# A change to a kernel

A Trainium2 kernel in raw Bass. Each change is traced through the code before it is run; then its result is given, and at the end why.

## The inputs

From the reference program:

~~~python
D_MODEL = 1024
BATCH = 1
SEQ = 512
DEPTH = 2
DEC_BATCH = 8
DEC_SEQ = 16
PAST_LEN = 128
CHUNK = 64
Q_BLOCK = 128
N_EVEN = (DEPTH + 1) // 2
N_ODD = DEPTH // 2
D_FF = ((8 * D_MODEL // 3 + 127) // 128) * 128
EPS = 1e-6
NEG_INF = -1e30
LRU_W = D_MODEL // 2
LRU_BLOCKS = 8
LRU_BLOCK = LRU_W // LRU_BLOCKS
LRU_C = 8.0
CONV_W = 4
FOX_HEADS = 8
FOX_DH = (D_MODEL // 2) // FOX_HEADS
FOX_W = FOX_HEADS * FOX_DH
EVEN_MIX_W = LRU_W + FOX_W
EVEN_PROJ = 2 * LRU_W + 3 * FOX_W + FOX_HEADS
DIFF_HEADS = 8
DIFF_DH = D_MODEL // (2 * DIFF_HEADS)
DIFF_W = DIFF_HEADS * 2 * DIFF_DH
ROT_DIM = DIFF_DH // 4
ROPE_THETA = 500000.0
kernel_name = 'streaming_hybrid_rglru_fox_diffattn_step'
_drawn_inputs = setup_inputs
def setup_inputs(seed: int = 0) -> dict:
    key = jax.random.key(seed)
    ks = jax.random.split(key, 24)
    nrm = jax.random.normal
    f32 = jnp.float32
    u = jax.random.uniform(ks[18], (N_EVEN, LRU_W), f32, 0.9, 0.999)
    s = u ** (1.0 / LRU_C)
    return {
        'x_prompt': nrm(ks[0], (BATCH, SEQ, D_MODEL), f32),
        'x_sample': nrm(ks[1], (DEC_BATCH, DEC_SEQ, D_MODEL), f32),
        'cache_fox_k': nrm(ks[2], (N_EVEN, DEC_BATCH, PAST_LEN, FOX_HEADS, FOX_DH), f32),
        'cache_fox_v': nrm(ks[3], (N_EVEN, DEC_BATCH, PAST_LEN, FOX_HEADS, FOX_DH), f32),
        'cache_fox_logf': jax.nn.log_sigmoid(2.0 + 0.5 * nrm(ks[4], (N_EVEN, DEC_BATCH, PAST_LEN, FOX_HEADS), f32)),
        'state_lru_h': 0.5 * nrm(ks[5], (N_EVEN, DEC_BATCH, LRU_W), f32),
        'state_lru_conv': nrm(ks[6], (N_EVEN, DEC_BATCH, CONV_W - 1, LRU_W), f32),
        'cache_diff_k': nrm(ks[7], (N_ODD, DEC_BATCH, PAST_LEN, DIFF_HEADS, 2 * DIFF_DH), f32),
        'cache_diff_v': nrm(ks[8], (N_ODD, DEC_BATCH, PAST_LEN, DIFF_HEADS, 2 * DIFF_DH), f32),
        'norm_g': 1.0 + 0.05 * nrm(ks[9], (DEPTH, 6, D_MODEL), f32),
        'w_ffn_in': nrm(ks[10], (DEPTH, 2, D_MODEL, 2 * D_FF), f32) * D_MODEL ** -0.5,
        'w_ffn_out': nrm(ks[11], (DEPTH, 2, D_FF, D_MODEL), f32) * D_FF ** -0.5,
        'w_in_even': nrm(ks[12], (N_EVEN, D_MODEL, EVEN_PROJ), f32) * D_MODEL ** -0.5,
        'b_fox_f': 2.0 + 0.5 * nrm(ks[13], (N_EVEN, FOX_HEADS), f32),
        'lru_conv_w': nrm(ks[14], (N_EVEN, CONV_W, LRU_W), f32) * CONV_W ** -0.5,
        'lru_conv_b': 0.01 * nrm(ks[15], (N_EVEN, LRU_W), f32),
        'lru_w_gates': nrm(ks[16], (N_EVEN, LRU_BLOCKS, LRU_BLOCK, 2 * LRU_BLOCK), f32) * LRU_BLOCK ** -0.5,
        'lru_b_gates': 0.01 * nrm(ks[17], (N_EVEN, LRU_BLOCKS, 2 * LRU_BLOCK), f32),
        'lru_lambda': jnp.log(s) - jnp.log1p(-s),
        'w_out_even': nrm(ks[19], (N_EVEN, EVEN_MIX_W, D_MODEL), f32) * EVEN_MIX_W ** -0.5,
        'w_in_odd': nrm(ks[20], (N_ODD, D_MODEL, 3 * DIFF_W), f32) * D_MODEL ** -0.5,
        'diff_lambda': 0.1 * nrm(ks[21], (N_ODD, 4, DIFF_DH), f32),
        'diff_subln_g': 1.0 + 0.05 * nrm(ks[22], (N_ODD, 2 * DIFF_DH), f32),
        'w_out_odd': nrm(ks[23], (N_ODD, DIFF_W, D_MODEL), f32) * DIFF_W ** -0.5,
    }
def setup_inputs(seed=0):
    import zlib
    import numpy as np
    out = dict(_drawn_inputs(seed))
    spreads = {}
    factors = {'lru_b_gates': 8.0}
    for name, (base, spread) in spreads.items():
        noise = np.random.default_rng([zlib.crc32(name.encode()), seed]).standard_normal(out[name].shape)
        drawn = base * np.exp(spread * noise) if base else spread * noise
        out[name] = jnp.asarray(drawn.astype(out[name].dtype))
    for name, factor in factors.items():
        out[name] = (out[name] * factor).astype(out[name].dtype)
    return out
~~~

## The kernel

This version passes the check below. Parts that the changes do not touch are left out, as marked.

~~~python
from contextlib import ExitStack
import concourse.bass as bass
from concourse import mybir
F32 = mybir.dt.float32
F32R = mybir.dt.float32r
ACT = mybir.ActivationFunctionType
ALU = mybir.AluOpType
AX = mybir.AxisListType
P = 128
EPS = 1e-6
D = 1024
KD = D // P
# ... lines 13 to 15 left out
TOK = SEQ + NS * TS
NT = TOK // P
NP = SEQ // P
FF = 2816
KF = FF // P
HALVES = [(0, 384), (384, 256)]
# ... lines 22 to 25 left out
DH = 64
# ... lines 27 to 33 left out
BW = 512
SLOT = D + HALVES[0][1]
# ... lines 36 to 42 left out
UNITS = {}
# ... lines 44 to 47 left out
    UNITS[_name] = _at
# ... lines 49 to 56 left out
RAW = {}
_last, _count = {}, [0] * 6
_order, _first = [0, 1, 2, 3], 0
for _u in range(_at):
    _f = ffn_of(_u)
    if _f is None:
        if _u and ffn_of(_u - 1) is not None:
            _order, _first = [RAW[_u - _i][0] for _i in (6, 5, 2, 1)], _u
        _b = _order[(_u - _first) % 4]
    else:
        _b = (_u - UNITS["A%d" % _f]) % 6
        _b = _b if _b > 3 else _order[(UNITS["A%d" % _f] - _first + (0, 2, 1, 3)[_b]) % 4]
    _count[_b] += 1
    RAW[_u] = (_b, _count[_b], _last.get(_b))
    _last[_b] = _u
RESULT = [(slot_no(UNITS[_n]), KD if _n[1] == "O" else KF) for _n in ("B0", "EO", "B1", "B2", "OO", "B3")]
MIX = {UNITS[_n] + _i for _n in ("EO", "OO") for _i in range(2 * KD)}
# ... lines 74 to 87 stand in the diff
XOF = {"P1": "B11", "P2": "B21", "P3": "B22", "P4": "T4", "P5": "T1", "P6": "T2", "P7": "T3"}
CHUNKS = {"EG": 0}
XT = {"pre0": 0, "pre1": 5, "yE": 10, "pre2": 15, "pre3": 20, "pre4": 25, "yO": 30, "pre5": 35}
# ... lines 91 to 97 left out
def build_trunk(nc, a, o):
    ctx = ExitStack()
    with ctx:
        top = [16512]
        def at_byte(name, size, shape, dt=F32, back=0):
            t = nc.alloc_sbuf_tensor_at(name, shape, dt, offset=top[0] - back)
            top[0] += size
            return t
        def sem(name):
# ... lines 107 to 112 stand in the diff
        x = at_byte("x", 4 * NT * D, [P, NT, D])
        raw = at_byte("raw", 16 * D, [P, 4, D])
# ... lines 115 to 120 stand in the diff
        w_apart = at_byte("w_apart", 0, [P, 4 * D], F32R, back=4 * (3 * NT * D - APART_AT))
        scratch = at_byte("scratch", 4 * D, [P, D])
        con = at_byte("con", 4 * C_ALL, [P, C_ALL])
        par = at_byte("par", 4 * CL * R_ALL, [P, CL, R_ALL])
        small = at_byte("small", 4 * 512, [P, 512])
        wf = at_byte("wf", 4 * KD * 2 * NH, [P, KD, 2 * NH], F32R)
# ... lines 127 to 139 left out
        xs = view(arena, 0, KD, TOK)
        p1_c = [view(scratch, HT * i, HT) for i in range(2)]
        u2_c = [view(scratch, 2 * HT, HT), view(arena, KF * TOK, HT)]
# ... lines 143 to 152 stand in the diff
            else:
                size = BW if n == BW else D if u in MIX else SLOT
                at0, t = u % 2 * 2 * size, w_all
# ... lines 156 to 172 left out
        hi_done = sem("hi_done")
# ... lines 174 to 176 left out
        op_hi, op_lo, prod_mm = sem("op_hi"), sem("op_lo"), sem("prod_mm")
        s1_done, s2_done, s3_done, s4_done = sem("s1_done"), sem("s2_done"), sem("s3_done"), sem("s4_done")
        p1_done, u2_done, u3_done = sem("p1_done"), sem("u2_done"), sem("u3_done")
        c11_done, c12_done, c22_done = sem("c11_done"), sem("c12_done"), sem("c22_done")
        silu1_done, silu2_done = sem("silu1_done"), sem("silu2_done")
        hid1_done, hid2_done = sem("hid1_done"), sem("hid2_done")
        xb_hi_done, xb_lo_done, t_add = sem("xb_hi_done"), sem("xb_lo_done"), sem("t_add")
# ... lines 184 to 194 left out
        xt_hi, xt_lo = sem("xt_hi"), sem("xt_lo")
# ... lines 196 to 273 left out
            return ps[:, b, at:at + n]
        def pair_bank(c, which, half, w):
            return bank(4 * (c % 2) + 2 * half + which, w)
# ... lines 277 to 289 stand in the diff
            dst = buf[:, 0:src.shape[-1]] if len(src.shape) == 2 else buf.rearrange("p (k n) -> p k n", n=P)
            sp.dma_start(dst, src).then_inc(raw_in[b], 16)
        def sp_pairs(sp, name, w, stride, pairs):
# ... lines 293 to 296 left out
            if name[0] == "A":
# ... lines 298 to 311 left out
        def sp_rows(sp, u0, w, blocks, rows, width=BW):
# ... lines 313 to 357 left out
        def _(sp):
# ... lines 359 to 377 left out
        def raw_wait(eng, u, it):
            b, count, _ = RAW[u]
            eng.wait_ge(raw_in[b], 16 * count + (0 if it is None else 16 * it))
# ... lines 381 to 390 left out
        def dve_lo(dve, u, it, n):
            v = slot_no(u)
            dve.wait_ge(hi_done, v + 1 if it is None else (v + 1) + 4 * it)
            hi, lo = w_slot(u, it, n)
# ... lines 395 to 399 left out
        def act_hi_b(act, u, it, k, g, free=True):
            act_hi(act, u, it, D, free)
            hi, _ = w_slot(u, it, D + HALVES[g][1])
            nc.scalar.activation(hi[:, D:], at_chunk(k, it, g), ACT.Copy).then_inc(hi_done, 1)
        def dve_lo_b(dve, u, it, k, g):
            dve_lo(dve, u, it, D)
            hi, lo = w_slot(u, it, D + HALVES[g][1])
            nc.vector.tensor_tensor(lo[:, D:], at_chunk(k, it, g), hi[:, D:].bitcast(F32),
                                    ALU.subtract).then_inc(lo_done, 1)
# ... lines 409 to 424 left out
        def act_hi_late(act, u0, k):
# ... lines 426 to 429 left out
            wh, _, hh, _ = late_slot(u0, k)
            nc.scalar.activation(wh, late_raw(u), ACT.Copy)
            nc.scalar.activation(hh, at_chunk(k, None, 1), ACT.Copy).then_inc(hi_done, 1)
        def dve_lo_late(dve, u0, k):
            u = u0 + k
            dve.wait_ge(hi_done, slot_no(u) + 1)
            wh, wl, hh, hl_ = late_slot(u0, k)
            nc.vector.tensor_tensor(wl, late_raw(u), wh.bitcast(F32), ALU.subtract)
            nc.vector.tensor_tensor(hl_, at_chunk(k, None, 1), hh.bitcast(F32), ALU.subtract).then_inc(lo_done, 1)
        def reg(base, it, per):
            return base if it is None else base + it * per
        def half_ready(eng, u0, c0, c, it, which, half):
            if half == 0:
                eng.wait_ge(a_mm, reg(2 * (c0 + c) + which + 1, it, 4))
            else:
                eng.wait_ge(used, reg(slot_no(u0) + 2 * c + which + 1, it, 4))
        def pair_raw(f, j, which):
            return raw_buf(RAW[UNITS["A%d" % f] + 2 * j + which][0])
        def pair_wait(eng, f, j, which):
            raw_wait(eng, UNITS["A%d" % f] + 2 * j + which, None)
        def operand_raw(f, name, j):
            half = {"P1": 0, "P5": 0, "P4": 1, "P6": 0, "P2": 1, "P3": 1, "P7": 0}[name]
            which = 1 if name in ("P4", "P5", "P6") else 0
            return pair_raw(f, j, which)[:, half * HK * P:(half + 1) * HK * P]
        def act_operand(act, f, i):
            name, j = SEQUENCE[i]
            summed = {"P7": s3_done, "P5": s1_done, "P6": s2_done, "P3": s4_done}.get(name)
            if summed is not None:
# ... lines 458 to 503 stand in the diff
            return NPROD * f + PLACE[name, j] + 1
        def act_after(act, f, i):
            name, j = SEQUENCE[i]
            g, (b1, b2, b5) = KF * f + j, pair_banks(j)
            if name == "P1":
                act.wait_ge(prod_mm, done_of(f, "P1", j))
                if g >= 2:
                    act.wait_ge(hid1_done, g - 1)
                nc.scalar.activation(p1_c[j % 2], bank(b1, HT), ACT.Copy).then_inc(p1_done, 1)
            elif name == "P6":
                act.wait_ge(prod_mm, done_of(f, "P6", j))
                if g >= 2:
                    act.wait_ge(hid2_done, g - 1)
                nc.scalar.activation(u2_c[j % 2], bank(b1, HT), ACT.Copy).then_inc(u2_done, 1)
            elif name == "P7":
                act.wait_ge(prod_mm, done_of(f, "P7", j))
                if g >= 2:
                    act.wait_ge(hid2_done, g - 1)
                nc.scalar.activation(u3_c[j % 2], bank(b1, HT), ACT.Copy).then_inc(u3_done, 1)
# ... lines 523 to 531 left out
        def dve_after(dve, f, i):
# ... lines 533 to 535 left out
            if name == "P2":
                dve.wait_ge(p1_done, g + 1)
                dve.wait_ge(prod_mm, done_of(f, "P2", j))
                nc.vector.tensor_tensor(p1, p1, bank(b2, HT), ALU.add).then_inc(c11_done, 1)
            elif name == "P7":
                dve.wait_ge(u3_done, g + 1)
                nc.vector.tensor_tensor(u3, u3, bank(b5, HT), ALU.add).then_inc(c22_done, 1)
            elif name == "P4":
                dve.wait_ge(silu1_done, g + 1)
                dve.wait_ge(prod_mm, done_of(f, "P4", j))
                nc.vector.tensor_tensor(hid[:, j, 0:HT], p1, bank(b1, HT), ALU.mult).then_inc(hid1_done, 1)
            elif name == "P3":
                dve.wait_ge(u2_done, g + 1)
                dve.wait_ge(prod_mm, done_of(f, "P3", j))
                nc.vector.tensor_tensor(u2, u2, bank(b5, HT), ALU.add).then_inc(c12_done, 1)
        def dve_up(dve, f, i):
            name, j = SEQUENCE[i]
            g = KF * f + j
            if name == "P3":
                dve.wait_ge(silu2_done, g + 1)
                dve.wait_ge(c22_done, g + 1)
# ... lines 557 to 628 stand in the diff
                    act_xb(act, f, X_FRONT[i])
                if 0 <= i - RING < NPROD and i - RING != THIRD[0]:
# ... lines 631 to 637 stand in the diff
                if i == NPROD + 2:
                    act.wait_ge(prod_mm, NPROD * (f + 1) - 2)
                    act.wait_ge(hid1_done, KF * f + 1)
                    act.wait_ge(hid2_done, KF * f + 1)
                    act_hi_b(act, b0, None, 0, 0, free=False)
                if 0 <= i - RING - 2 < NPROD and i - RING - 2 not in (THIRD[1], LAST_P2):
                    act_silu(act, f, i - RING - 2)
                if i == THIRD_LATE + 3:
                    act_silu(act, f, THIRD[1])
            act.wait_ge(prod_mm, NPROD * (f + 1))
# ... lines 648 to 660 left out
            act_norm_rest(act, p, nxt)
        def dve_ffn(dve, f, p, nxt):
            b0 = UNITS["B%d" % f]
# ... lines 664 to 677 stand in the diff
                    dve_after(dve, f, THIRD[1])
                if i == NPROD + 2:
                    dve.wait_ge(hid1_done, KF * f + 1)
                    dve.wait_ge(hid2_done, KF * f + 1)
                    dve_lo_b(dve, b0, None, 0, 0)
                if 0 <= i - RING - 3 < NPROD:
                    dve_up(dve, f, i - RING - 3)
# ... lines 685 to 692 left out
                dve_lo_b(dve, b0 + k, None, k, 0)
            for k in range(KF):
# ... lines 695 to 700 stand in the diff
            if meanwhile:
# ... lines 702 to 717 stand in the diff
                    pe.wait_ge(c11_done, g - 1)
                if name == "P5" and j == 2:
                    pe.wait_ge(c11_done, g - 1)
                if name == "P5" and j >= 3 or (name, j) == ("P2", 4):
                    pe.wait_ge(c12_done, g - 1)
                if name == "P6":
                    pe.wait_ge(p1_done, g + 1)
                if name == "P7":
                    pe.wait_ge(u2_done, g + 1)
                if name == "P4":
                    pe.wait_ge(u3_done, g + 1)
                if name == "P3":
                    pe.wait_ge(c22_done, g + 1)
# ... lines 731 to 749 stand in the diff
                        nc.tensor.matmul(dst, wh, xl[:, k, :], start=False, stop=False, skip_group_check=True)
                        mm = nc.tensor.matmul(dst, wh, xh[:, k, :], start=False, stop=(k == HK - 1), skip_group_check=True)
                mm.then_inc(prod_mm, 1)
        def pe_pairs(pe, name, p, chunks):
            u0, c0 = UNITS[name], CHUNKS[name]
            def product(c, it, which, half):
# ... lines 756 to 759 left out
                if which == 0 and (it is not None or c0 + c >= 2):
                    pe.wait_ge(h_done, reg(2 * (c0 + c - 2) + half + 1, it, 4))
                dst = pair_bank(c, which, half, w)
                hi, lo = w_slot(u, it, D)
                for k in range(KD):
                    wh, wl = hi[:, k * P:(k + 1) * P], lo[:, k * P:(k + 1) * P]
                    xh, xl = xT_hi[:, k, at0:at0 + w], xT_lo[:, k, at0:at0 + w]
                    nc.tensor.matmul(dst, wl, xh, start=(k == 0), stop=False)
# ... lines 768 to 789 left out
        def pe_row_unit(pe, u, it, k, lhs, tiles, start, stop, before=None, done=None):
            pe.wait_ge(lo_done, reg(slot_no(u) + 1, it, 2))
            wh, wl = w_slot(u, it, D)
            for t in tiles:
                if before:
                    before(t)
                xh, xl = lhs(u, it, k, t)
# ... lines 797 to 804 left out
        def pe_last_units(pe, u, k, operands):
            pe.wait_ge(lo_done, slot_no(u) + 2)
            for t in TILES[1]:
                for n in range(2):
                    dst = bank(M_BANK[t] + n)
                    for j in range(2):
                        wh, wl, xh, xl = operands(k + j, t, n)
# ... lines 812 to 818 left out
        def slot_lhs(u, it, k, t):
            at0 = D + t * P
            hi, lo = w_slot(u, it, SLOT)
# ... lines 822 to 824 left out
        def late_operands(u0):
            def operands(k, t, n):
                wh, wl, hh, hl_ = late_slot(u0, k, n)
# ... lines 828 to 830 left out
        def mix_operands(u0):
            def operands(k, t, n):
                hi, lo = w_slot(u0 + k, None, D)
# ... lines 834 to 836 left out
        def pe_second_group(pe, u, p, rows, operands):
            for k in range(rows - 2):
                pe.wait_ge(lo_done, slot_no(u + k) + 1)
                for t in TILES[1]:
                    if k == 0 and t == 3 and rows == KF:
                        pe.wait_ge(hid2_done, KF * (AFTER.index(p) + 1))
                    if k == 0 and t == 4:
                        pe.wait_ge(m_out, 5 * p + 1)
                    for n in range(2):
                        dst = bank(M_BANK[t] + n)
                        wh, wl, xh, xl = operands(k, t, n)
# ... lines 848 to 897 left out
        def act_norm_first(act, p, k, rows):
            for t in TILES[0]:
# ... lines 900 to 903 left out
                if p < 5 and k == PE_TURN[rows][t] + 2:
                    act_xt(act, "pre%d" % (p + 1), t, t)
                    if t == 2:
                        act_xb_first(act, p)
        def act_xb_first(act, p):
            f = FFN_PRE.get("pre%d" % (p + 1))
            if f is not None:
                act.wait_ge(xt_hi, XT["pre%d" % (p + 1)] + 3)
                act.wait_ge(xt_ps, XT["pre%d" % (p + 1)] + 3)
                act_xb(act, f, "B11")
# ... lines 914 to 930 stand in the diff
                if f is None:
                    act_hi(act, nxt[0] + 2 + i, None, nxt[1]).then_inc(hi_done, 1)
                sq_x(act, p, 3 + i)
            act_xt(act, "pre%d" % (p + 1), 3, 3)
            if f is None and nxt[1] == BW:
                act_hi(act, nxt[0] + 4, None, BW).then_inc(hi_done, 1)
            if f is None:
                act_xt(act, "pre%d" % (p + 1), 4, 4)
# ... lines 939 to 952 stand in the diff
            nc.scalar.activation(wf[:, :, 0:NH], wf_raw, ACT.Copy).then_inc(wf_hi_done, 1)
            act_xt(act, "pre0", 3, 3)
# ... lines 955 to 987 left out
        def dve_norm_first(dve, p, k, rows):
# ... lines 989 to 991 left out
            for t in TILES[0]:
# ... lines 993 to 996 left out
                if p < 5 and k == PE_TURN[rows][t] + 2:
                    if "pre%d" % (p + 1) not in FFN_PRE:
                        dve_xt(dve, "pre%d" % (p + 1), t, t)
                    elif t == 2:
                        dve_xb_first(dve, p)
        def dve_xb_first(dve, p):
            f = FFN_PRE["pre%d" % (p + 1)]
            dve_xb(dve, f, "B11")
# ... lines 1005 to 1031 stand in the diff
                return
            dve_xt(dve, "pre%d" % (p + 1), 3, 3)
            if nxt[1] == BW:
                dve_lo(dve, nxt[0] + 4, None, BW).then_inc(lo_done, 1)
            dve_xt(dve, "pre%d" % (p + 1), 4, 4)
# ... lines 1037 to 1046 stand in the diff
            dve.wait_ge(par_ps, 1)
# ... lines 1048 to 1053 stand in the diff
            link(dve, nc.vector.tensor_tensor(lamc[:, 0:1], lamc[:, 2:3], lamc[:, 3:4], ALU.subtract))
            link(dve, nc.vector.tensor_scalar(lamc[:, 0:1], lamc[:, 0:1], LAM_INIT, None, ALU.add))
            nc.vector.tensor_scalar(lamc[:, 1:2], lamc[:, 0:1], -1.0, None, ALU.mult)
            dve_first_t(dve, 0)
        def pe_xt(pe, name, j, t, c0=0):
            i = XT[name] + j
# ... lines 1060 to 1063 left out
            if j == 2 and name in FFN_PRE:
                pe.wait_ge(xt_hi, i - 1)
            elif j == 2:
                pe.wait_ge(xt_lo, XT_LO[name] + 1)
            for c in range(c0, KD):
# ... lines 1069 to 1094 left out
        def xt_src(j, c0, b=None):
            at0 = (XT_BANK[j] if b is None else b) * 512
            return psf[:, at0 + c0 * P:at0 + D].rearrange("p (c n) -> p c n", n=P)
        def act_xt(act, name, j, t, c0=0):
            i = XT[name] + j
            act.wait_ge(xt_ps, i + 1)
            if name == "yO":
                act.wait_ge(subg_done, 1)
                nc.scalar.activation(xT_hi[:, :, t * P:(t + 1) * P], xt_src(j, 0, Y_TURN[j][1]), ACT.Copy, scale=sub_g).then_inc(xt_hi, 1)
            elif name in FFN_PRE:
                nc.scalar.activation(xs[:, :, t * P:(t + 1) * P], xt_src(j, 0), ACT.Copy).then_inc(xt_hi, 1)
            else:
                b = Y_EVEN[j] if name == "yE" else None
                nc.scalar.activation(xT_hi[:, c0:KD, t * P:(t + 1) * P], xt_src(j, c0, b), ACT.Copy).then_inc(xt_hi, 1)
        def dve_xt(dve, name, j, t, c0=0):
            i = XT[name] + j
            dve.wait_ge(xt_hi, i + 1)
            hi = xT_hi[:, c0:KD, t * P:(t + 1) * P].bitcast(F32)
            lo = xT_lo[:, c0:KD, t * P:(t + 1) * P]
            if name == "yO":
                dve.wait_ge(subg_done, 1)
                nc.vector.scalar_tensor_tensor(lo, xt_src(j, 0, Y_TURN[j][1]), sub_g, hi, ALU.mult, ALU.subtract).then_inc(xt_lo, 1)
            else:
                b = Y_EVEN[j] if name == "yE" else None
                nc.vector.tensor_tensor(lo, xt_src(j, c0, b), hi, ALU.subtract).then_inc(xt_lo, 1)
# ... lines 1120 to 1124 left out
        def pool_gain_pre(pool, p):
            if p:
                pool.wait_ge(tok_ready, READY["pre%d" % (p - 1)] + NT)
            if p == 5:
                pool.wait_ge(tok_ready, READY["yO"] + NT)
# ... lines 1130 to 1136 stand in the diff
        vcount, scount, pool_count = [0], [0], [0]
        def link(dve, ins):
            vcount[0] += 1
# ... lines 1140 to 1149 left out
        def block_tile(name, u, it, k, t):
            wh, wl = w_slot(u, it, BW)
            xh, xl = xt_lhs(u, it, k, t)
            dst = block_bank(name, t)
            nc.tensor.matmul(dst, xl, wh, start=(k == 0), stop=False)
# ... lines 1155 to 1204 left out
        def act_block_out(act, name, b, dest, t0, scale):
            for t in range(NT):
# ... lines 1207 to 1212 left out
                nc.scalar.activation(dest(t), block_bank(name, t), ACT.Copy, scale=scale).then_inc(t_out, 1)
# ... lines 1214 to 1364 left out
        def pe_sample_own(pe, odd):
            _, v, n = kv(odd)
# ... lines 1367 to 1374 left out
        def pe_sample_turn(pe, odd):
            _, _, n = kv(odd)
# ... lines 1377 to 1381 left out
        def act_sample(act, odd):
            kT, v, n = kv(odd)
            sp_, sat = s_sp[odd], s_sat[odd]
            def keys(s):
# ... lines 1386 to 1391 left out
                nc.scalar.activation(kts[s % 2][:, 0:n, 0:PAST], psf[:, 0:n * P].rearrange("p (c t) -> p c t", t=PAST),
                                     ACT.Copy).then_inc(kt_done, 1)
# ... lines 1394 to 1402 left out
            def turn(s):
# ... lines 1404 to 1407 left out
                nc.scalar.activation(sat, bank(7, P), ACT.Copy).then_inc(sat_done, 1)
            keys(0)
            for s in range(NS + 1):
# ... lines 1411 to 1416 left out
                if not odd and s < CL:
                    nc.scalar.activation(xT_hi[:, s, :], gate[:, s, :], ACT.Copy).then_inc(ya_hi, 1)
# ... lines 1419 to 1429 left out
        def dve_sample(dve, odd):
# ... lines 1431 to 1498 left out
            for s in range(NS):
# ... lines 1500 to 1505 left out
                if not odd and s < CL:
                    dve.wait_ge(ya_hi, s + 1)
                    nc.vector.tensor_tensor(xT_lo[:, s, :], gate[:, s, :], xT_hi[:, s, :].bitcast(F32),
                                            ALU.subtract).then_inc(lru_end, 1)
# ... lines 1510 to 1612 left out
        def act_prompt(act, odd):
# ... lines 1614 to 1616 left out
            for j in range(NSTEP + d + (2 if odd else 0)):
                if j < NSTEP:
# ... lines 1619 to 1621 left out
                    if not odd and i == 0:
# ... lines 1623 to 1627 left out
                        nc.scalar.activation(negc[:, (h + 1) % 2, :], bank(6), ACT.Copy).then_inc(nc_done, 1)
# ... lines 1629 to 1648 left out
                if odd and j >= d + 2:
                    _, i, h = st[j - d - 2]
                    act_square_head(act, i, h)
                if d <= j < NSTEP + d:
# ... lines 1653 to 1659 left out
                    nc.scalar.activation(pt, bank((4 if odd else 2) + n % 2, w).rearrange("p (k n) -> p k n", n=P),
                                         ACT.Copy).then_inc(pt_done, 1)
# ... lines 1662 to 1764 left out
        def dve_even_pairs(dve):
            u0, c0 = UNITS["EG"], CHUNKS["EG"]
# ... lines 1767 to 1770 left out
            for c in range(CL):
# ... lines 1772 to 1788 left out
                dve.wait_ge(h_done, 2 * (c0 + c + 1))
# ... lines 1790 to 1810 left out
        def act_forget(act):
            act.wait_ge(f_mm, 1)
            for half, (at0, w) in enumerate(HALVES):
                nc.scalar.activation(f_rows[:, at0:at0 + w], ps[0:2 * NH, 5 + half, 0:w], ACT.Copy).then_inc(f_out, 1)
# ... lines 1815 to 1995 left out
        def rope(dve, k):
            xs = tok[:, :, :].rearrange("p t (s e) -> p t s e", e=DH)
# ... lines 1998 to 2010 left out
        def _(act):
# ... lines 2012 to 2020 left out
            nc.scalar.activation(hl_rows[0:64, :], ps[0:64, 7, :], ACT.Copy).then_inc(hl_copied, 1)
# ... lines 2022 to 2044 left out
        def _(dve):
# ... lines 2046 to 2083 left out
        def _(pe):
# ... lines 2085 to 2122 left out
        def _(pool):
# ... lines 2124 to 2230 left out
~~~

## The check

Each version is built for the chip and then run in the instruction-level simulator with its race detector on. The run must end, and the outputs must be finite and agree with the reference within bounds. A version can fail by a data race, a semaphore race, a deadlock, NaN or inf, wrong values, a read of memory that it has not written, or a refusal by the build. The simulator fills memory that was never written with NaN and refuses most reads of bytes that still belong to an earlier tile.

## Change 1, to the kernel above

~~~diff
--- before.py
+++ after.py
@@ -74,14 +74,17 @@
 APART = {UNITS[_n] + _i for _n in ("EG", "OT") for _i in range(2)}
 HT = TOK // 2
 HK = KD // 2
-SEQUENCE = [("P1", 0), ("P1", 1), ("P2", 0), ("P2", 1), ("P1", 2), ("P2", 2)]
-SEQUENCE += [(name, j) for name in ("P5", "P6", "P7", "P4", "P3") for j in range(2)]
-SEQUENCE += [("P5", 2), ("P1", 3), ("P6", 2), ("P2", 3), ("P7", 2), ("P5", 3), ("P4", 2), ("P6", 3), ("P3", 2), ("P7", 3)]
-SEQUENCE += [(name, j - back) for j in range(4, KF + 1)
+SEQUENCE = [("P1", 0), ("P2", 0), ("P1", 1), ("P2", 1), ("P5", 0), ("P1", 2), ("P6", 0), ("P2", 2), ("P7", 0), ("P5", 1)]
+SEQUENCE += [("P4", 0), ("P6", 1), ("P3", 0), ("P7", 1), ("P5", 2), ("P4", 1), ("P6", 2), ("P3", 1), ("P7", 2)]
+SEQUENCE += [(name, j - back) for j in range(3, KF + 1)
              for name, back in (("P1", 0), ("P5", 0), ("P4", 1), ("P6", 0), ("P2", 0), ("P3", 1), ("P7", 0))
              if j - back < KF]
 NPROD = len(SEQUENCE)
 PLACE = {key: i for i, key in enumerate(SEQUENCE)}
+WHOLE = 2
+SPLIT = [i for i, (_, j) in enumerate(SEQUENCE) if j >= WHOLE]
+SPLIT_NO = {i: n for n, i in enumerate(SPLIT)}
+NSPLIT = len(SPLIT)
 RING, AHEAD = 5, 4
 XB_ORDER = ["B11", "B21", "T1", "T2", "T3", "T4", "B22"]
 XB = {"T1": 0, "T2": 2, "T3": 4, "T4": 6, "B21": 8, "B11": 10, "B22": 12}
@@ -107,6 +110,7 @@
             return ctx.enter_context(nc.semaphore(name))
         BLOCK = HK * HT * 4
         xb = at_byte("xb", 14 * BLOCK, [P, 14, HK, HT], F32R)
+        xb_f32 = at_byte("xb_f32", 0, [P, 14, HK, HT], back=14 * BLOCK)
         xT_hi = at_byte("xT_hi", 0, [P, KD, TOK], F32R, back=14 * BLOCK)
         xT_lo = at_byte("xT_lo", 0, [P, KD, TOK], F32R, back=10 * BLOCK)
         tok = at_byte("tok", 0, [P, NT, D], back=4 * BLOCK)
@@ -115,6 +119,7 @@
         W_ALL = 4 * SLOT
         w_all = at_byte("w_all", 4 * W_ALL, [P, W_ALL], F32R)
         att = at_byte("att", 0, [P, 3456], back=4 * (W_ALL - 4 * BW))
+        w_f32 = at_byte("w_f32", 0, [P, W_ALL], back=4 * W_ALL)
         gain = at_byte("gain", 8 * D, [P, 2, D])
         APART_AT = 8 * TOK
         arena = at_byte("arena", 12 * NT * D, [P, 3 * NT * D])
@@ -143,10 +148,16 @@
         u3_c = [view(arena, KF * TOK + HT * (i + 1), HT) for i in range(2)]
         def raw_buf(b):
             return raw[:, b, :] if b < 4 else gain[:, b - 4, :]
+        def ring_at(n):
+            return W_ALL - 2 * HK * P * (RING - (n - AHEAD) % RING)
         def w_ring(i):
-            t, at0 = (w_apart, 2 * HK * P * i) if i < AHEAD else \
-                (w_all, W_ALL - 2 * HK * P * (RING - (i - AHEAD) % RING))
+            n = SPLIT_NO[i]
+            t, at0 = (w_apart, 2 * HK * P * n) if n < AHEAD else (w_all, ring_at(n))
             return t[:, at0:at0 + HK * P], t[:, at0 + HK * P:at0 + 2 * HK * P]
+        S2_SLOT = [AHEAD + 3, AHEAD + 4]
+        def whole_s2(j):
+            at0 = ring_at(S2_SLOT[j])
+            return w_f32[:, at0:at0 + HK * P]
         def w_slot(u, it, n):
             if it is None and u in APART:
                 at0, size, t = u % 2 * 2 * D, D, w_apart
@@ -277,13 +288,19 @@
         M_BANK = [2, 0, 4, 6, 2]
         XT_BANK = [0, 4, 0, 2, 6]
         O_BANK = [0, 1, 4, 3, 2]
+        def split_count(f, i):
+            return NSPLIT * f + SPLIT_NO[i] + 1
         def sp_unit(sp, u, it, src):
             b, _, prev = RAW[u]
             if it is not None:
                 sp.wait_ge(lo_done, slot_no(u) - 3 + 4 * it)
             elif prev is not None and ffn_of(prev) is not None:
                 f = ffn_of(prev)
-                sp.wait_ge(op_lo, NPROD * f + PLACE["P3", (prev - UNITS["A%d" % f]) // 2] + 1)
+                i = PLACE["P3", (prev - UNITS["A%d" % f]) // 2]
+                if i in SPLIT_NO:
+                    sp.wait_ge(op_lo, split_count(f, i))
+                else:
+                    sp.wait_ge(prod_mm, NPROD * f + i + 1)
             elif prev is not None:
                 sp.wait_ge(lo_done, slot_no(prev) + 1)
             buf = raw_buf(b)
@@ -458,46 +475,55 @@
                 act.wait_ge(summed, KF * f + j + 1)
             else:
                 pair_wait(act, f, j, 1 if name == "P4" else 0)
-            if i >= AHEAD + RING:
-                act.wait_ge(prod_mm, NPROD * f + i - RING + 1)
-            elif i >= AHEAD and f:
+            n = SPLIT_NO[i]
+            if n >= AHEAD + RING:
+                act.wait_ge(prod_mm, NPROD * f + SPLIT[n - RING] + 1)
+            elif n in S2_SLOT:
+                act.wait_ge(prod_mm, done_of(f, "P6", S2_SLOT.index(n)))
+            elif n >= AHEAD and f:
                 act.wait_ge(used, slot_no(UNITS["A%d" % f]))
             nc.scalar.activation(w_ring(i)[0], operand_raw(f, name, j), ACT.Copy).then_inc(op_hi, 1)
         def dve_operand(dve, f, i):
             name, j = SEQUENCE[i]
-            dve.wait_ge(op_hi, NPROD * f + i + 1)
+            dve.wait_ge(op_hi, split_count(f, i))
             hi, lo = w_ring(i)
             nc.vector.tensor_tensor(lo, operand_raw(f, name, j), hi.bitcast(F32), ALU.subtract).then_inc(op_lo, 1)
         def quarters(f, j):
             h = HK * P
             gate_t, up_t = pair_raw(f, j, 0), pair_raw(f, j, 1)
             return gate_t[:, 0:h], gate_t[:, h:D], up_t[:, 0:h], up_t[:, h:D]
+        def operand_free(dve, f, name, j):
+            if j < WHOLE:
+                dve.wait_ge(prod_mm, done_of(f, name, j))
+            else:
+                dve.wait_ge(op_lo, split_count(f, PLACE[name, j]))
         def dve_first_sums(dve, f, j):
             a11, a12, a21, a22 = quarters(f, j)
             g = KF * f + j
-            dve.wait_ge(op_lo, NPROD * f + PLACE["P1", j] + 1)
+            operand_free(dve, f, "P1", j)
             pair_wait(dve, f, j, 1)
             nc.vector.tensor_tensor(a11, a11, a21, ALU.subtract).then_inc(s3_done, 1)
             dve.wait_ge(s3_done, g + 1)
             nc.vector.tensor_tensor(a21, a21, a22, ALU.add).then_inc(s1_done, 1)
         def dve_s2(dve, f, j):
             a11, a12, a21, a22 = quarters(f, j)
-            dve.wait_ge(op_lo, NPROD * f + PLACE["P5", j] + 1)
+            if j >= WHOLE:
+                operand_free(dve, f, "P5", j)
             dve.wait_ge(s3_done, KF * f + j + 1)
-            nc.vector.tensor_tensor(a21, a22, a11, ALU.subtract).then_inc(s2_done, 1)
+            nc.vector.tensor_tensor(whole_s2(j) if j < WHOLE else a21, a22, a11, ALU.subtract).then_inc(s2_done, 1)
+        def dve_s4(dve, f, j):
+            a11, a12, a21, a22 = quarters(f, j)
+            operand_free(dve, f, "P2", j)
+            dve.wait_ge(s2_done, KF * f + j + 1)
+            nc.vector.tensor_tensor(a12, a12, whole_s2(j) if j < WHOLE else a21, ALU.subtract).then_inc(s4_done, 1)
         def dve_sums(dve, f, i):
             name, j = SEQUENCE[i]
-            a11, a12, a21, a22 = quarters(f, j)
-            if (name, j) == ("P4", 1):
-                dve_first_sums(dve, f, 2)
-            if name == "P1" and j >= 3:
+            if name == "P1" and j > WHOLE:
                 dve_first_sums(dve, f, j)
-            if name == "P5" and j >= 2:
+            if name == "P5" and j >= WHOLE:
                 dve_s2(dve, f, j)
-            if name == ("P7" if j < 2 else "P5" if j < 4 else "P2"):
-                dve.wait_ge(op_lo, NPROD * f + PLACE["P2", j] + 1)
-                dve.wait_ge(s2_done, KF * f + j + 1)
-                nc.vector.tensor_tensor(a12, a12, a21, ALU.subtract).then_inc(s4_done, 1)
+            if j >= WHOLE and name == ("P5" if j == WHOLE else "P2"):
+                dve_s4(dve, f, j)
         def pair_banks(j):
             return (2, 3, 1) if j == 2 else (0, 1, 6) if j % 2 == 0 else (4, 5, 7)
         def done_of(f, name, j):
@@ -557,72 +583,58 @@
                 nc.vector.tensor_tensor(hid[:, j, HT:TOK], u2_c[j % 2], u3_c[j % 2], ALU.mult).then_inc(hid2_done, 1)
         def xs_quarter(r, c):
             return xs[:, HK * r:HK * (r + 1), HT * c:HT * (c + 1)]
-        XB_AT = {"B11": (0, 0), "B21": (1, 0), "T1": (0, 0), "T2": (0, 0), "T3": (0, 1), "T4": (1, 0), "B22": (1, 1)}
-        T_NO = {"T1": 1, "T3": 2, "T2": 3, "T4": 4}
+        XB_AT = {"B11": (0, 0), "B21": (1, 0), "B22": (1, 1)}
+        T_NO = {"T1": 1, "T2": 2, "T3": 3, "T4": 4}
+        def x_whole(name):
+            return xb_f32[:, XB[name] + 1] if name in T_NO else xs_quarter(*XB_AT[name])
         def act_xb(act, f, name):
             if name in T_NO:
                 act.wait_ge(t_add, 4 * f + T_NO[name])
             if name == "B22":
                 act.wait_ge(xt_ps, XT["pre%d" % (BEFORE[f] + 1)] + NT)
-            nc.scalar.activation(xb[:, XB[name]], xs_quarter(*XB_AT[name]), ACT.Copy).then_inc(xb_hi_done, 1)
+            nc.scalar.activation(xb[:, XB[name]], x_whole(name), ACT.Copy).then_inc(xb_hi_done, 1)
         def dve_xb(dve, f, name):
+            if name in T_NO:
+                dve.wait_ge(prod_mm, done_of(f, {x: p for p, x in XOF.items()}[name], WHOLE - 1))
             dve.wait_ge(xb_hi_done, 7 * f + XB_ORDER.index(name) + 1)
-            nc.vector.tensor_tensor(xb[:, XB[name] + 1], xs_quarter(*XB_AT[name]), xb[:, XB[name]].bitcast(F32),
+            nc.vector.tensor_tensor(xb[:, XB[name] + 1], x_whole(name), xb[:, XB[name]].bitcast(F32),
                                     ALU.subtract).then_inc(xb_lo_done, 1)
         def dve_t1(dve, f, t):
             xt0 = XT["pre%d" % (BEFORE[f] + 1)]
             c0, c1 = max(t * P, HT) - HT, (t + 1) * P - HT
-            if t == 2:
-                dve.wait_ge(xb_lo_done, 7 * f + 1)
             if t < NT - 1:
                 dve.wait_ge(xt_hi, xt0 + t + 1)
                 b12 = xs[:, 0:HK, HT + c0:HT + c1]
             else:
                 dve.wait_ge(xt_ps, xt0 + NT)
                 b12 = xt_src(t, 0)[:, 0:HK, :]
-            t1 = nc.vector.tensor_tensor(xs[:, 0:HK, c0:c1], b12, xs[:, 0:HK, c0:c1], ALU.subtract)
+            t1 = nc.vector.tensor_tensor(x_whole("T1")[:, :, c0:c1], b12, xs[:, 0:HK, c0:c1], ALU.subtract)
             if t == NT - 1:
                 t1.then_inc(t_add, 1)
         def dve_t(dve, f, name):
-            out, plus, minus = {"T3": ((0, 1), (1, 1), (0, 1)), "T2": ((0, 0), (1, 1), (0, 0)),
-                                "T4": ((1, 0), (1, 0), (0, 0))}[name]
-            if name == "T3":
-                dve.wait_ge(t_add, 4 * f + 1)
+            b12, b21, b22 = xs_quarter(0, 1), xs_quarter(1, 0), xs_quarter(1, 1)
+            plus, minus = {"T2": (b22, x_whole("T1")), "T3": (b22, b12), "T4": (x_whole("T2"), b21)}[name]
+            if name == "T2":
                 dve.wait_ge(xt_hi, XT["pre%d" % (BEFORE[f] + 1)] + NT)
-            else:
-                dve.wait_ge(xb_lo_done, 7 * f + {"T2": 3, "T4": 2}[name])
+                dve.wait_ge(t_add, 4 * f + T_NO["T1"])
             if name == "T4":
-                dve.wait_ge(t_add, 4 * f + 3)
-            nc.vector.tensor_tensor(xs_quarter(*out), xs_quarter(*plus), xs_quarter(*minus),
-                                    ALU.subtract).then_inc(t_add, 1)
+                dve.wait_ge(t_add, 4 * f + T_NO["T2"])
+            nc.vector.tensor_tensor(x_whole(name), plus, minus, ALU.subtract).then_inc(t_add, 1)
         def dve_first_t(dve, f):
-            dve_first_sums(dve, f, 0)
-            dve_t1(dve, f, 2)
-            dve_t1(dve, f, 3)
-            dve_operand(dve, f, 4)
-            dve_operand(dve, f, 5)
-            dve_t1(dve, f, 4)
-            dve_operand(dve, f, 6)
-            dve_first_sums(dve, f, 1)
-            dve_xb(dve, f, "T1")
-            dve_t(dve, f, "T3")
-            dve_operand(dve, f, 7)
-            dve_t(dve, f, "T2")
+            for t in range(2, NT):
+                dve_t1(dve, f, t)
         FFN_A = ["A0", "A1", "A2", "A3"]
         THIRD = (PLACE["P1", 2], PLACE["P2", 2])
         LAST_P2 = PLACE["P2", KF - 1]
         THIRD_LATE = PLACE["P4", 0] + RING + 1
-        X_FRONT = {8: "T2", 10: "T3", 12: "T4", 14: "B22"}
+        X_FRONT = {14: "T1", 16: "T2", 18: "T3", 20: "T4", 21: "B22"}
         def act_ffn(act, f, p, nxt):
             b0 = UNITS["B%d" % f]
             act.wait_ge(ss_x_done, 5 * (BEFORE[f] + 1) + NT)
-            act_operand(act, f, 4)
-            act_operand(act, f, 5)
-            act_operand(act, f, 6)
             xt0 = XT["pre%d" % (BEFORE[f] + 1)]
             act.wait_ge(xt_ps, xt0 + NT)
             nc.scalar.activation(xs[:, HK:, 4 * P:], xt_src(4, HK), ACT.Copy)
-            act_xb(act, f, "T1")
+            act.wait_ge(t_add, 4 * f + T_NO["T1"])
             nc.scalar.activation(xs[:, 0:HK, 4 * P:], xt_src(4, 0)[:, 0:HK, :], ACT.Copy).then_inc(xt_hi, 1)
             for i in range(RING, NPROD + RING + 3):
                 if i in X_FRONT:
@@ -631,7 +643,7 @@
                     act_after(act, f, i - RING)
                 if i == THIRD_LATE:
                     act_after(act, f, THIRD[0])
-                if 6 < i < NPROD:
+                if i in SPLIT_NO:
                     act_operand(act, f, i)
                 if i == NPROD + 1:
                     act_silu(act, f, LAST_P2)
@@ -664,14 +676,25 @@
             for i in range(RING, NPROD + RING + 4):
                 if i in X_FRONT:
                     dve_xb(dve, f, X_FRONT[i])
-                if 7 < i < NPROD:
+                if i in SPLIT_NO:
                     dve_operand(dve, f, i)
-                if i in (6, 7):
-                    dve_s2(dve, f, i - 6)
-                elif 9 < i < NPROD:
                     dve_sums(dve, f, i)
+                if i == 5:
+                    dve_t(dve, f, "T2")
+                if i == 6:
+                    dve_s2(dve, f, 0)
+                if i == 7:
+                    dve_t(dve, f, "T3")
+                if i == 8:
+                    dve_first_sums(dve, f, 1)
+                    dve_s2(dve, f, 1)
                 if i == 9:
                     dve_t(dve, f, "T4")
+                    dve_s4(dve, f, 0)
+                if i == 11:
+                    dve_s4(dve, f, 1)
+                if i == 13:
+                    dve_first_sums(dve, f, WHOLE)
                 if 0 <= i - RING < NPROD and i - RING != THIRD[1]:
                     dve_after(dve, f, i - RING)
                 if i == THIRD_LATE + 1:
@@ -695,6 +718,16 @@
                 dve_lo_late(dve, b0 + KF, k)
                 dve_norm_first(dve, p, k, KF)
             dve_norm_rest(dve, p, nxt)
+        def pe_whole_ready(pe, f, name, j):
+            g = KF * f + j
+            if name in ("P1", "P2"):
+                pair_wait(pe, f, j, 0)
+            elif name == "P4":
+                pair_wait(pe, f, j, 1)
+            else:
+                pe.wait_ge({"P5": s1_done, "P6": s2_done, "P7": s3_done, "P3": s4_done}[name], g + 1)
+            if XOF[name] in T_NO:
+                pe.wait_ge(t_add, 4 * f + T_NO[XOF[name]])
         def pe_pairs_ffn(pe, f, meanwhile=None):
             pre_ = "pre%d" % (BEFORE[f] + 1)
             pe.wait_ge(xt_hi, XT[pre_] + 3)
@@ -702,16 +735,17 @@
                 meanwhile()
             for i, (name, j) in enumerate(SEQUENCE):
                 g, (b1, b2, b5) = KF * f + j, pair_banks(j)
-                if i == AHEAD - 1:
+                if i == PLACE["P2", 1]:
                     pe_xt(pe, pre_, 3, 3)
-                if i == AHEAD:
                     pe_xt(pe, pre_, 4, 4)
-                    pe.wait_ge(xt_hi, XT[pre_] + 4)
-                if i == AHEAD + 2:
+                if i == PLACE["P5", 0]:
                     pe.wait_ge(xt_hi, XT[pre_] + NT)
-                pe.wait_ge(op_lo, NPROD * f + i + 1)
-                if j == 0:
-                    pe.wait_ge(xb_hi_done, 7 * f + XB_ORDER.index(XOF[name]) + 1)
+                if j < WHOLE:
+                    pe_whole_ready(pe, f, name, j)
+                else:
+                    pe.wait_ge(op_lo, split_count(f, i))
+                if j == WHOLE:
+                    pe.wait_ge(xb_lo_done, 7 * f + XB_ORDER.index(XOF[name]) + 1)
                 if name == "P1" and j >= 3:
                     pe.wait_ge(hid1_done, g - 1)
                 if name == "P2" and j >= 3:
@@ -731,19 +765,15 @@
                 if f == 0 and i == PLACE["P5", 1]:
                     pe.wait_ge(par_done, 1)
                 dst = bank({"P2": b2, "P5": b5, "P3": b5}.get(name, b1), HT)
-                hi, lo = w_ring(i)
-                xh, xl = xb[:, XB[XOF[name]]], xb[:, XB[XOF[name]] + 1]
                 fresh = name in ("P1", "P2", "P5")
-                if j == 0:
+                if j < WHOLE:
+                    w = whole_s2(j) if name == "P6" else operand_raw(f, name, j)
                     for k in range(HK):
-                        wh, wl = hi[:, k * P:(k + 1) * P], lo[:, k * P:(k + 1) * P]
-                        nc.tensor.matmul(dst, wl, xh[:, k, :], start=fresh and k == 0, stop=False, skip_group_check=True)
-                        nc.tensor.matmul(dst, wh, xh[:, k, :], start=False, stop=False, skip_group_check=True)
-                    pe.wait_ge(xb_lo_done, 7 * f + XB_ORDER.index(XOF[name]) + 1)
-                    for k in range(HK):
-                        wh = hi[:, k * P:(k + 1) * P]
-                        mm = nc.tensor.matmul(dst, wh, xl[:, k, :], start=False, stop=(k == HK - 1), skip_group_check=True)
+                        mm = nc.tensor.matmul(dst, w[:, k * P:(k + 1) * P], x_whole(XOF[name])[:, k, :],
+                                              start=fresh and k == 0, stop=(k == HK - 1), skip_group_check=True)
                 else:
+                    hi, lo = w_ring(i)
+                    xh, xl = xb[:, XB[XOF[name]]], xb[:, XB[XOF[name]] + 1]
                     for k in range(HK):
                         wh, wl = hi[:, k * P:(k + 1) * P], lo[:, k * P:(k + 1) * P]
                         nc.tensor.matmul(dst, wl, xh[:, k, :], start=fresh and k == 0, stop=False, skip_group_check=True)
@@ -914,17 +944,11 @@
                 act_xb(act, f, "B21")
         def act_norm_rest(act, p, nxt):
             f = FFN_PRE.get("pre%d" % (p + 1))
-            if f is not None:
-                for i in range(2):
-                    act_operand(act, f, i)
-            elif nxt:
+            if nxt:
                 for i in range(2):
                     act_hi(act, nxt[0] + i, None, nxt[1]).then_inc(hi_done, 1)
             sq_m(act, p, 3)
             sq_m(act, p, 4)
-            if f is not None:
-                for i in range(2, AHEAD):
-                    act_operand(act, f, i)
             if p == 5:
                 return
             for i in range(2):
@@ -939,14 +963,11 @@
         def act_norm_start(act):
             for t in TILES[0]:
                 sq_x(act, -1, t)
-            act_operand(act, 0, 0)
             for t in TILES[0]:
                 act_xt(act, "pre0", t, t)
-            act_xb_first(act, -1)
-            for i in range(1, AHEAD):
-                act_operand(act, 0, i)
             for t in TILES[1]:
                 sq_x(act, -1, t)
+            act_xb_first(act, -1)
             act.wait_ge(lam_sum, 1)
             nc.scalar.activation(lamc[:, 2:4], lamc[:, 0:2], ACT.Exp).then_inc(lam_exp, 1)
             act.wait_ge(par_in, 16 * 9)
@@ -1005,27 +1026,22 @@
             dve_xb(dve, f, "B21")
         def dve_norm_rest(dve, p, nxt):
             f = FFN_PRE.get("pre%d" % (p + 1))
-            if f is not None:
-                for i in range(2):
-                    dve_operand(dve, f, i)
-            elif nxt:
+            if nxt:
                 for i in range(2):
                     dve_lo(dve, nxt[0] + i, None, nxt[1]).then_inc(lo_done, 1)
             post_gain(dve, p, 3)
             post_add(dve, p, 3)
             post_gain(dve, p, 4)
-            if f is not None:
-                dve_operand(dve, f, 2)
             if f is None and nxt:
                 dve_lo(dve, nxt[0] + 2, None, nxt[1]).then_inc(lo_done, 1)
             post_add(dve, p, 4)
             if p == 5:
                 return
-            if f is not None:
-                dve_operand(dve, f, 3)
             pre(dve, p, 3)
             if f is None:
                 dve_lo(dve, nxt[0] + 3, None, nxt[1]).then_inc(lo_done, 1)
+            else:
+                dve_first_sums(dve, f, 0)
             pre(dve, p, 4)
             if f is not None:
                 dve_first_t(dve, f)
@@ -1037,10 +1053,6 @@
         def dve_norm_start(dve):
             for t in TILES[0]:
                 pre(dve, -1, t)
-            dve_operand(dve, 0, 0)
-            dve_xb_first(dve, -1)
-            for i in range(1, AHEAD):
-                dve_operand(dve, 0, i)
             dve.wait_ge(par_in, 16 * 9)
             link(dve, nc.vector.tensor_tensor(lam_pr, lam_in[:, 0:4:2, :], lam_in[:, 1:4:2, :], ALU.mult))
             nc.vector.tensor_reduce(lamc[:, 0:2], lam_pr, AX.X, ALU.add).then_inc(lam_sum, 1)
@@ -1048,6 +1060,8 @@
             nc.vector.tensor_copy(par[:, :, :], bank(7, CL * R_ALL).rearrange("p (c r) -> p c r", r=R_ALL)).then_inc(par_done, 1)
             for t in TILES[1]:
                 pre(dve, -1, t)
+            dve_xb_first(dve, -1)
+            dve_first_sums(dve, 0, 0)
             dve.wait_ge(wf_hi_done, 1)
             nc.vector.tensor_tensor(wf[:, :, NH:], wf_raw, wf[:, :, 0:NH].bitcast(F32), ALU.subtract).then_inc(wf_lo_done, 1)
             dve.wait_ge(lam_exp, 1)
@@ -1130,7 +1144,7 @@
             pool.dma_start(gain[:, 1, :], a["norm_g"][GAIN_PRE[p][0], GAIN_PRE[p][1]].partition_broadcast(P))\
                 .then_inc(gpre_in, 16)
         def pool_ffn(pool, f):
-            pool.wait_ge(op_lo, NPROD * (f + 1))
+            pool.wait_ge(op_lo, NSPLIT * (f + 1))
             pool_gain_post(pool, AFTER[f])
             if AFTER[f] < 5:
                 pool_gain_pre(pool, AFTER[f] + 1)
~~~

### Trace

1. Hunks in order.
- SEQUENCE is reordered. WHOLE=2, SPLIT, SPLIT_NO and NSPLIT are new.
- `xb_f32` and `w_f32` alias `xb` and `w_all`.
- `w_ring` is indexed by split number, and `whole_s2` sits in ring slots 7 and 8.
- `sp_unit` waits on op_lo or prod_mm. `act_operand` and `dve_operand` count splits.
- The DVE sums, s2 and s4 are rearranged. T1..T4 move from `xs` to xb blocks 1, 3, 5, 7.
- The `act_ffn` and `dve_ffn` schedules and X_FRONT change.
- PE gets `pe_whole_ready` and plain fp32 matmuls for j<2.
- The norm start and rest lose operand work and gain `dve_first_sums(f, 0)`. The pool waits for NSPLIT.

2. Sequence. 0 P1,0; 1 P2,0; 2 P1,1; 3 P2,1; 4 P5,0; 5 P1,2; 6 P6,0; 7 P2,2; 8 P7,0; 9 P5,1; 10 P4,0; 11 P6,1; 12 P3,0; 13 P7,1; 14 P5,2; 15 P4,1; 16 P6,2; 17 P3,1; 18 P7,2; 19 P1,3; 20 P5,3; 21 P4,2; 22 P6,3; 23 P2,3; 24 P3,2. The total is 19+19·7+2 = 154 = 7·22, each product once. Splits n=0.. are 5,7,14,16,18,19,20,21,22,23; all start at i≥5, where the ACT and DVE loops begin.

3. Names and space. `xb_f32` uses back=14·BLOCK right after xb, so it has the same start. `w_f32` uses back=4·W_ALL after w_all; `att` adds 0. Both are F32, and raw, gain and xs are used as F32 tensors too, so stationary and moving operands agree in dtype. N=320 fits one bank. The new tensors add no bytes.

4. Does whole_s2 collide with older w_all content? In slot 7 `whole_s2` takes elements 3584..4095 and in slot 8 it takes 4608..5119. `dve_s2` has no `used` wait. It waits on s3_done, issued after `operand_free`, which waits for prod_mm of P1,0 of this f. TensorE matmuls complete in program order by the Trainium skill's TensorE page, so all older readers are finished.

5. Is whole_s2 overwritten early? n=7 (i=21, P4,2) waits P6,0. The other reader is s4(0) on DVE. ACT trip 18 already waited for P7,1 (14 products), behind P3,0, which waited s4_done. For n=8 (i=22) ACT waits s2_done of j=3, issued by DVE at trip 20, after s4(1) at trip 11 on the strict-FIFO queue. Both reads precede the overwrite.

6. T buffers. T1 goes to xb block 1, formerly xT_hi. `dve_first_t` follows first_sums(0), hence P1,0, so older PE reads of xT and of late slots are over. T1 pieces: t=2 columns 0..63, t=3 64..191, t=4 192..319; 320 in all. T2 waits t_add 1, T4 waits t_add 2; DVE issues T2, T3, T4 at trips 5, 7, 9, so T_NO matches increments. P5,0/P6,0/P7,0/P4,0 wait 1/2/3/4.

7. The in-place `dve_xb` writes the lo part over the whole T. Could PE still read it? It waits `done_of(f, ..., WHOLE - 1)`: T1 at trip 14 needs P5,1 (9); T2 at 16 P6,1 (11); T3 at 18 P7,1 (13); T4 at 20 P4,1 (15). ACT's read of the same block precedes through xb_hi_done. Input and output have identical patterns. X_FRONT order equals XB_ORDER, so the xb counts hold; P5,2, P6,2, P7,2, P4,2, P3,2 wait 3,4,5,6,7.

8. Arithmetic. T1=B12−B11, T2=B22−T1, T3=B22−B12, T4=T2−B21. After first_sums, a11 is A11−A21 and a21 is A21+A22; s2=A22−(A11−A21); s4=A12−s2. These keep the old formulas. P4 reads untouched a22, P3 reads a12 after s4_done. First sums for j<2 wait for the PE read of a11; s4 waits for P2's. The a21 write has no earlier PE reader, and P6 for j<2 reads whole_s2.

9. Does the moved first_sums(0) deadlock the norm tail? DVE waits for P1,0 before pre(4). PE index 0 needs xt_hi+3 (tiles 0..2), the first raw unit and `meanwhile`, which is left out in part. The transposes of tiles 3 and 4 come at index 3. Indices 0..2 need only tiles 0..2. For f=0, par_ps is waited earlier, and pre(4) precedes first_sums. No cycle appears in printed lines.

10. Transposed banks. Tile 3 uses banks 2-3, tile 4 uses 6-7. P1,2 writes bank 2 at index 5, and P5,0 writes bank 6 at 4. Index 4 waits xt_hi+NT; ACT makes that last increment only after t_add T1, so DVE's direct PSUM read is also over. Par in bank 7 was copied by DVE before pre(4). The order is closed.

11. Middle trips. P7,0 needs u2(0), ACT trip 11; ACT trip 8 silu needs c11(0), DVE trip 6; ACT trip 10 needs c11(1), DVE trip 8. P4,0 needs u3(0), ACT 13. THIRD_LATE=16: ACT copies P1,2 after hid1(0), DVE 15, needing only P4,0. P6,2 then has p1_done 3. P7,1 needs u2(1), ACT 16. P4,1 needs u3(1), ACT 18, and DVE's T4 at 20 waits on P4,1. ACT 21 copies P6,2 after hid2(0), DVE 20, with silu2 at ACT 19. P1,3 needs hid1(1), DVE 20. ACT n=9 (i=23) waits 19 products; index 18 needs u2(2), ACT 21. From j=4 on, the distance is RING again. Nothing waits on its own successor.

12. Banks of pair 2: P5,2 starts in bank 1, and `c11_done, g - 1` covers P2,0's reader. P5,3 waits c12 of pair 1; P2,4 waits c12(2).

13. Raw reuse. Units 6,7 reuse the j=0 buffers and wait prod_mm 13 (P3,0), last of that pair's products. The next raw_in increment cannot occur before PE passed its waits. Gain rows hold j%3==2 only, all split, so `NSPLIT * (f + 1)` frees them for the pool.

14. Does hid overwrite xs while whole products read it? If hid starts at arena 0 (the line is left out), hid1(0) lands on B11 row 0 at DVE 15, after P1,1; hid2(4) lands on B22 far after P3,1 and dve_xb B22. w_apart splits n=0..3 finish long before hid row 8.

15. End trips: the last splits are P4,21 and P3,21, and prod_mm NPROD·(f+1) is unchanged. LAST_P2 stays consistent.

16. Weighing: no fault follows from the printed lines. The riskiest access is the in-place lo write over T, closed by `dve.wait_ge(prod_mm, done_of(...))`. What remains open is only the left-out lines such as `meanwhile` and hidden waits on op_lo. The forecast is that it passes.

Verdict before the run: it passes the check (chance of passing: 80 in 100).

### Result

The version failed with a data race.

~~~text
RaceCondition: Single-core race (core 0)
READ(w_all_56) without proper synchronization with prior op WRITE(w_all_56) which is Activation instruction #272, but this READ is only synchronized with Activation instructions through #270.
Prior Instruction I-2105 : ACT Activation out=[dt.float32r@w_all_56_set+1024:[[5632, 128], [1, 384]]] in=[dt.float32@arena_60_set:[[15360, 128], [1, 384]], 0, 1, 0] func=ActivationFunctionType.Copy  update:S[hi_done]++1
Current Instruction I-14515 :  PE Matmult wait:S[c22_done]>=22 out=[dt.float32@ps_set+3584:[[4096, 128], [1, 320]]] in=[dt.float32r@xb_49_set+15360:[[17920, 128], [1, 320]], dt.float32r@w_all_56_set+1024:[[5632, 128], [1, 128]]] start_tensor_calc=False stop_tensor_calc=False tile_size=(128, 128) tile_position=(0, 0) 
Prior Instruction Traceback:
  File 
~~~

## Trying a fix

The PE instruction is P3 of pair 21 in f=0 (`c22_done>=22`, bank 7), reading the weight's low part at `w_all` 1024. ACT #272 is the prior write: the last 384 columns of B0's first high part, 1024 to 1407, from `act_hi_b(act, b0, None, 0, 0, free=False)`. That call waits only for `NPROD * (f + 1) - 2`, so the last two products must lie above 2815. Before, index 153 gave (153-4)%5 = 4 and index 152 gave 3: elements 3584 upward. Numbered by split, the last is n=139, and (139-4)%5 = 0 puts it at 512 to 1535. The changed `w_ring` numbering set this off. A repair must keep the last two operands clear. Anchoring `ring_at` to `NSPLIT` does that and keeps the early conversion; a longer wait would give it up.

~~~diff
--- before.py
+++ after.py
@@ -150,5 +150,5 @@
             return raw[:, b, :] if b < 4 else gain[:, b - 4, :]
         def ring_at(n):
-            return W_ALL - 2 * HK * P * (RING - (n - AHEAD) % RING)
+            return W_ALL - 2 * HK * P * (RING - (n - NSPLIT) % RING)
         def w_ring(i):
             n = SPLIT_NO[i]
~~~

Splits 138 and 139 move to 3584 and 4608, above B0's slot, and split 137 at 2560 is covered by the existing wait. Reuse distance stays five, so the counts hold. `whole_s2` moves to 2560 and 3584 with its ring numbers 7 and 8 and keeps their waits; its writes still follow P1,0. No space is added. The remaining risk is a later fault in f=1 to 3 or an unprinted user of `w_all`, which seems the smaller likelihood. Chance of passing: 82 in 100.

The patched version gave wrong values.

~~~text
output 0 (1, 512, 1024): relative error 8.235e-01 (under 2e-2 is asked for); farthest at (0, 312, 891): -4.851861000061035 for 4.718221187591553
output 1 (8, 16, 1024): relative error 2.361e-06 (under 2e-2 is asked for); farthest at (6, 0, 316): -0.3053832948207855 for -0.3054056763648987
output 2 (1, 1, 512, 8, 64): relative error 4.983e-01 (under 2e-2 is asked for); farthest at (0, 0, 131, 1, 45): -1.2325198650360107 for 1.637497901916504
output 3 (1, 1, 512, 8, 64): relative error 4.980e-01 (under 2e-2 is asked for); farthest at (0, 0, 138, 5, 56): -2.2599141597747803 for 0.5483593344688416
output 4 (1, 1, 512, 8): relative error 3.818e-01 (under 2e-2 is asked for); farthest at (0, 0, 38, 0): -1.2451003789901733 for -0.4862357974052429
output 5 (1, 1, 512): relative error 9.759e-02 (under 2e-2 is asked for); farthest at (0, 0, 156): 0.43246737122535706 for -0.05133833736181259
[cut]
~~~

### A second try, on top of the first

The first cause held and its patch stands: the race is gone, and wrong values that it hid now show. Output 1, tokens 512 to 639, agrees to 2.361e-06, while the prompt outputs are off, farthest at tokens such as 131, 138 and 38. That points at columns 0 to 319, which use P1, P2 and P4 beyond what both halves share. The old `dve_t` row for T4 was plus (1, 0), minus (0, 0), thus B21 − T2. The new one is `"T4": (x_whole("T2"), b21)`, thus T2 − B21. P4 is still accumulated onto u3 with `start=False`, so the up half needs U3 + A22·(B21 − T2), and the new row flips its sign. Step 8 passed this formula. T1, T2, T3 and the weight sums kept their signs. The T4 operands have to be swapped back.

~~~diff
--- before.py
+++ after.py
@@ -614,5 +614,5 @@
         def dve_t(dve, f, name):
             b12, b21, b22 = xs_quarter(0, 1), xs_quarter(1, 0), xs_quarter(1, 1)
-            plus, minus = {"T2": (b22, x_whole("T1")), "T3": (b22, b12), "T4": (x_whole("T2"), b21)}[name]
+            plus, minus = {"T2": (b22, x_whole("T1")), "T3": (b22, b12), "T4": (b21, x_whole("T2"))}[name]
             if name == "T2":
                 dve.wait_ge(xt_hi, XT["pre%d" % (BEFORE[f] + 1)] + NT)
~~~

Every use of T4, whole for pairs 0 and 1 and split afterwards, takes the restored sign, so C21 is again U3 + P4 for the first 320 tokens. Only the order of two operands changes: no wait, count or address does. The last run ended without a race or NaN, and the untouched half agreed to 2.361e-06. A second numeric slip confined to the first half would still show, but P1 and P2 read their old quarters. Chance of passing: 96 in 100.

The patched version passed the check.

The runs confirm both patches together: no race, and values agree; the patched version was not run on a chip. It cures both faults and adds no wait. Waiting in `act_hi_b`'s caller for `NPROD * (f + 1)` would also close the first, giving up the early conversion. "That call waits only" is false: `hid1_done` and `hid2_done` are waited too. P1 also feeds u2, hence both halves. "The untouched half agreed" claims too much: output 1 covers only tokens 512 to 639 of that half, which begins at token 320.

## Why change 1 failed

The rule comes from the code: a write that starts while the last two products may still run must find their ring slots outside the B unit's slot. The `hid1_done` and `hid2_done` waits there concern pair 0 and do not make the write wait for those products. Before, the ring phase of the last index protected them. A chip is exposed too: the Trainium skill says engines run independently and unsynchronized access is a real hazard.

Second rule: P4 accumulates without start, so the sign of T4 is the sign of its term.

The trace in hindsight. Step 15's "`prod_mm` NPROD·(f+1) is unchanged" is true but stops short. It never placed n = 139 in the ring, nor looked at the earlier wait `NPROD * (f + 1) - 2` beside an unchanged `act_hi_b`. Step 11 stopped at "the distance is RING again", which covers ring-against-ring reuse only. Evaluating `ring_at(139)` against SLOT would have shown the race.

Step 8 was false for T4: "T4=T2−B21" does not "keep the old formulas". The removed table has `"T4": ((1, 0), (1, 0), (0, 0))`, with T2 then stored in (0, 0). The race stopped the version first; once it was gone, the wrong values showed.

Step 16's "no fault follows from the printed lines" was false, since the T4 sign stands in the printed diff. Its open items were not where the faults lay.

To carry over. When a ring is renumbered by a new count, compute the addresses of its last slots and compare them with any next-phase write that waits for fewer than all products. When a subtraction is rewritten, compare plus and minus, and the sign with which the result is then used, with the removed code.
